# A change to a kernel

A Trainium2 kernel in Tile. Each change is traced through the code before it is run; then its result is given, and at the end why.

## The inputs

From the reference program:

~~~python
D_MODEL = 1024
BATCH = 1
SEQ = 1024
DEPTH = 1
CTX_LEN = 256
GRID_W = 64
D_RNN = 1024
N_LRU_BLOCKS = 16
LRU_BLOCK = D_RNN // N_LRU_BLOCKS
CONV_W = 4
LRU_C = 8.0
N_HEADS = 16
HEAD_DIM = 64
D_NA = N_HEADS * HEAD_DIM
WIN_R = 8
WIN_C = 16
QBLK_C = 16
KBLK_C = 32
ROPE_BASE = 10000.0
N_EXPERTS = 16
D_EXPERT = 2048
EC_CAPACITY = 2
IN_SIZES = (D_RNN, D_RNN, D_NA, D_NA, D_NA, D_MODEL, D_MODEL)
N_IN = sum(IN_SIZES)
EPS = 1e-6
NEG_INF = -1e30
kernel_name = 'hybrid_rglru_natten_ecmoe_dit_layer'
_drawn_inputs = setup_inputs
def setup_inputs(seed: int = 0) -> dict:
    key = jax.random.key(seed)
    ks = jax.random.split(key, 24)
    f32 = jnp.float32
    def nrm(k, shape, fan_in):
        return jax.random.normal(k, shape, f32) * (fan_in ** -0.5)
    def small(k, shape):
        return 0.02 * jax.random.normal(k, shape, f32)
    u = jax.random.uniform(ks[14], (DEPTH, 2, D_RNN), f32, minval=0.9, maxval=0.999)
    p = u ** (1.0 / LRU_C)
    lam = jnp.log(p) - jnp.log1p(-p)
    return {
        'x': jax.random.normal(ks[0], (BATCH, SEQ, D_MODEL), f32),
        'c': jax.random.normal(ks[1], (BATCH, D_MODEL), f32),
        'ctx': jax.random.normal(ks[2], (BATCH, CTX_LEN, D_MODEL), f32),
        'c_ctx': jax.random.normal(ks[3], (D_MODEL,), f32),
        'w_mod': nrm(ks[4], (DEPTH, D_MODEL, 6 * D_MODEL), D_MODEL),
        'b_mod': small(ks[5], (DEPTH, 6 * D_MODEL)),
        'w_in': nrm(ks[6], (DEPTH, D_MODEL, N_IN), D_MODEL),
        'b_in': small(ks[7], (DEPTH, N_IN)),
        'conv_w': nrm(ks[8], (DEPTH, CONV_W, D_RNN), CONV_W),
        'conv_b': small(ks[9], (DEPTH, D_RNN)),
        'lru_wa': nrm(ks[10], (DEPTH, 2, N_LRU_BLOCKS, LRU_BLOCK, LRU_BLOCK), LRU_BLOCK),
        'lru_ba': small(ks[11], (DEPTH, 2, D_RNN)),
        'lru_wi': nrm(ks[12], (DEPTH, 2, N_LRU_BLOCKS, LRU_BLOCK, LRU_BLOCK), LRU_BLOCK),
        'lru_bi': small(ks[13], (DEPTH, 2, D_RNN)),
        'lru_lambda': lam,
        'na_rpb': 0.1 * jax.random.normal(ks[15], (DEPTH, N_HEADS, 2 * WIN_R - 1, 2 * WIN_C - 1), f32),
        'w_proj_rnn': nrm(ks[16], (DEPTH, D_RNN, D_MODEL), D_RNN),
        'w_proj_na': nrm(ks[17], (DEPTH, D_NA, D_MODEL), D_NA),
        'w_out': nrm(ks[18], (DEPTH, D_MODEL, D_MODEL), D_MODEL),
        'w_router': nrm(ks[19], (DEPTH, D_MODEL, N_EXPERTS), D_MODEL),
        'w_exp_gate': nrm(ks[20], (DEPTH, N_EXPERTS, D_MODEL, D_EXPERT), D_MODEL),
        'w_exp_up': nrm(ks[21], (DEPTH, N_EXPERTS, D_MODEL, D_EXPERT), D_MODEL),
        'w_exp_down': nrm(ks[22], (DEPTH, N_EXPERTS, D_EXPERT, D_MODEL), D_EXPERT),
        'final_norm': 1.0 + small(ks[23], (D_MODEL,)),
    }
def setup_inputs(seed=0):
    import zlib
    import numpy as np
    out = dict(_drawn_inputs(seed))
    spreads = {}
    factors = {'lru_ba': 22.211, 'lru_bi': 8.0, 'na_rpb': 23.407, 'final_norm': 8.725}
    for name, (base, spread) in spreads.items():
        noise = np.random.default_rng([zlib.crc32(name.encode()), seed]).standard_normal(out[name].shape)
        drawn = base * np.exp(spread * noise) if base else spread * noise
        out[name] = __import__('jax').numpy.asarray(drawn.astype(out[name].dtype))
    for name, factor in factors.items():
        out[name] = (out[name] * factor).astype(out[name].dtype)
    return out
~~~

## The kernel

This version passes the check below. Parts that the changes do not touch are left out, as marked.

~~~python
from collections import deque
from itertools import chain, repeat
import numpy as np
import concourse.bacc as bacc
import concourse.bass as bass
import concourse.tile as tile
from concourse import mybir
from concourse.bass_utils import run_bass_kernel_spmd
from concourse.masks import make_identity
F32 = mybir.dt.float32
F32R = mybir.dt.float32r
I32 = mybir.dt.int32
# ... lines 13 to 43 left out
SKIP1, SKIP2 = 7, 7
# ... lines 45 to 52 left out
class Stream:
# ... lines 54 to 56 left out
        self.lo_engine, self.held = k.nc.vector, []
# ... lines 58 to 108 left out
        slot = self.pfree.popleft()
        hi = slot[0].tile([128, 2048], F32R, name=slot[1] + "h", tag=slot[1] + "h")
        lo = slot[0].tile([128, 2048], F32R, name=slot[1] + "l", tag=slot[1] + "l")
# ... lines 112 to 125 left out
        self.held = []
    def drop(self):
        later, self.held = self.held[1:], self.held[:1]
        self.release()
        self.held = later
# ... lines 131 to 143 left out
        hi, lo = self.take(hold, most)
        return hi.rearrange("p (k n) -> p k n", k=8), lo.rearrange("p (k n) -> p k n", k=8)
def weave(*gens):
    live = [[0.0, n, g] for n, g in enumerate(gens)]
    while live:
        live.sort(key=lambda e: (e[0], e[1]))
        e = live[0]
        try:
            e[0] = next(e[2])
        except StopIteration:
            live.remove(e)
class Kernel:
    def __init__(self, tc, I, out, dbg=None):
        self.tc, self.nc, self.I, self.out, self.dbg = tc, tc.nc, I, out, dbg or {}
# ... lines 158 to 213 left out
        I = self.I
# ... lines 215 to 266 left out
    def unit(self, out, hi, lo, c0, tok, n, step=None):
# ... lines 268 to 272 left out
    def stage_qkv(self):
        nc, I, S = self.nc, self.I, self.S
# ... lines 275 to 355 left out
        def later(g):
            for k in range(9):
                if k < 8:
                    turn(g, k, "pt")
                if k > 0:
                    fill(g, k - 1)
                yield
# ... lines 363 to 374 left out
        def modulate(i, copy):
            pm = ps.tile([4, 256], F32, name="pt", tag="pt", bufs=2)
            for k in range(8):
                if i in parts:
                    for n, part in enumerate(parts[i]):
# ... lines 380 to 384 left out
        def columns(i):
            a, h = i // 4, i % 4 // 2
            if h not in pcs:
                pcs[h] = ps.tile([128, 4, 2, 4], F32, name="pv", tag="pv", bufs=2)
# ... lines 389 to 421 left out
        units = [ps.tile([128, 512], F32, name="pq", tag="pq", bufs=4) for x in range(2)]
        def products(x, w, ks):
            hi, lo = w
            cs = slice((x % 2) * 128, (x % 2 + 1) * 128)
            for k in ks:
                self.mm3(units[x], hi[:, k, cs], lo[:, k, cs], self.xh[:, k, :512], self.xl[:, k, :512], k == 0, k == 7)
# ... lines 428 to 440 left out
        units += [ps.tile([128, 512], F32, name="pq", tag="pq", bufs=4) for x in range(2)]
# ... lines 442 to 480 left out
            load(1)
            for _ in range(IDLE):
                yield
            for g in range(4):
                acc = pl.tile([128, D], F32, name="macc", tag="macc", bufs=2)
                rows = []
                for n in range(2):
                    rows.append(pl.tile([1, 512], F32, name="mrow", tag="mrow", bufs=2))
                    nc.sync.dma_start(rows[n], I["bmod"][g:g + 1, n * 512:(n + 1) * 512])
                for i in range(4):
                    w = ws.popleft()
                    a = acc[:, i * 256:(i + 1) * 256]
                    nc.vector.tensor_scalar(a, w[:, 0:256], sil_c[:, 0:1], None, op0=ALU.mult)
                    for k in range(1, 8):
                        nc.vector.scalar_tensor_tensor(a, w[:, k * 256:(k + 1) * 256], sil_c[:, k:k + 1], a,
                                                       op0=ALU.mult, op1=ALU.add)
                        if k == 3:
                            yield
                    load(4 * g + i + 2)
                    yield
                for n in range(2):
                    ns = slice(n * 512, (n + 1) * 512)
                    r = rows[n]
                    pm = ps.tile([1, 512], F32, name="pt", tag="pt", bufs=2)
                    nc.tensor.matmul(pm, self.ones, acc[:, ns], start=True, stop=True)
                    nc.vector.tensor_add(r, r, pm)
                    if g == 0:
                        nc.vector.tensor_scalar(r, r, 0.5, None, op0=ALU.mult)
                    elif g == 2:
                        nc.vector.tensor_scalar(r, r, 1.0, None, op0=ALU.add)
                    nc.sync.dma_start(self.d_mod[g:g + 1, ns], r)
                    yield
        side = []
        def beside():
            for s in side:
                next(s, None)
        def evict(which, g, x, pm, n):
            r = p.tile([128, 512], F32, name="qr", tag=f"qr{x}", bufs=2)
            if which == "q":
                nc.scalar.activation(r[:, :n], pm[:, :n], AF.Identity, scale=0.125,
                                     bias=bq8[:, 2 * g + x:2 * g + x + 1])
            else:
                nc.scalar.activation(r[:, :n], pm[:, :n], AF.Identity, bias=self.pk("bk", 2 * g + x))
            return r
        def turned(which, g, a, b, tok, n):
            if tok < SEQ:
                cs, sn = cos[:, tok:tok + n], sin[:, tok:tok + n]
                t1 = p.tile([128, 512], F32, name="t1", tag="t1", bufs=2)
                t2 = p.tile([128, 512], F32, name="t2", tag="t2", bufs=2)
                nc.vector.tensor_mul(t1, a, cs)
                nc.gpsimd.tensor_mul(t2, b, sn)
                nc.vector.tensor_mul(a, a, sn)
                nc.gpsimd.tensor_mul(b, b, cs)
                nc.vector.tensor_sub(t1, t1, t2)
                nc.vector.tensor_add(b, a, b)
                a = t1
            dst = self.d_q if which == "q" else self.d_k
            out_parts(dst, g, 0, a, tok, n)
            out_parts(dst, g, 1, b, tok, n)
        def rotary(which, g, hi, lo, tok, n, steps=(None, None)):
            ab = []
            for x in range(2):
                pm = ps.tile([128, 512], F32, name="pq", tag="pq", bufs=4)
                self.unit(pm[:, :n], hi, lo, x * 128, tok, n, steps[x])
                ab.append(evict(which, g, x, pm, n))
                beside()
            turned(which, g, *ab, tok, n)
        def late(gen, skip):
            steps = chain(repeat(None, skip), gen)
            return lambda: next(steps, None)
        hat(1)
        for k in (4, 5):
            products(0, q, (k,))
            products(1, q, (k,))
            turn(0, k + 2, "pt")
            products(2, kw, (k,))
            products(3, kw, (k,))
            fill(0, k + 2)
        for t in range(8, 10):
            load_x(t, nc.gpsimd)
# ... lines 561 to 566 stand in the diff
        more = rest()
        for x, w in ((0, q), (1, q), (2, kw), (3, kw)):
            for k in (6, 7):
                products(x, w, (k,))
                next(more, None)
            units[x] = evict("qk"[x // 2], 0, x % 2, units[x], 512)
        for g in range(4):
            if g == 0:
                hi, lo = kw
                rotary("q", 0, *q, 512, 512, (lambda: next(more, None),) * 2)
# ... lines 577 to 583 stand in the diff
                nc.gpsimd.dma_start(bv, raw(I["bv"], 0, [[0, 128], [1, D]]))
                side = [mod_rows()]
                rotary("k", 0, hi, lo, 1024, 256)
            else:
                hi, lo = S.take8()
                for tok in (0, 512):
                    rotary("q", g, hi, lo, tok, 512)
                hi, lo = S.take8()
                for tok, n in ((0, 512), (512, 512), (1024, 256)):
                    rotary("k", g, hi, lo, tok, n)
            hi, lo = S.take8()
            for t2 in range(5):
                pm = ps.tile([128, 2, 256], F32, name="pv", tag=("pv", "pt")[t2 % 2], bufs=2)
                for u in range(2):
                    t = 2 * t2 + u
                    for k in range(8):
                        xs = slice(t * 128, (t + 1) * 128)
                        self.mm3(pm[:, u, :], self.xh[:, k, xs], self.xl[:, k, xs], hi[:, k, :], lo[:, k, :],
                                 k == 0, k == 7)
                o = pl.tile([128, 2, 256], F32, name="vo", tag="vo", bufs=4)
                nc.vector.tensor_add(o, pm, bv[:, None, g * 256:(g + 1) * 256].to_broadcast([128, 2, 256]))
                nc.sync.dma_start(raw(self.d_v, 2 * t2 * 128 * D + g * 256, [[D, 128], [128 * D, 2], [1, 256]]), o)
                beside()
        for s in side:
            for _ in s:
                pass
        cps.__exit__(None, None, None)
        cpl.__exit__(None, None, None)
        cp.__exit__(None, None, None)
    def softplus_neg(self, pool):
        nc = self.nc
        lam = self.pk("lam")
        n = 16
        t = pool.tile([128, NT], F32, name="xc", tag="xc", bufs=1)
        a, e, z, z2, acc = (t[:, i * n:(i + 1) * n] for i in range(5))
        nc.vector.tensor_scalar(a, lam, -1.0, None, op0=ALU.mult)
        nc.vector.tensor_tensor(a, a, lam, op=ALU.max)
        nc.scalar.activation(e, a, AF.Exp, scale=-1.0)
        nc.vector.tensor_scalar(z, e, 2.0, None, op0=ALU.add)
        nc.vector.reciprocal(z, z)
        nc.vector.tensor_mul(z, z, e)
        nc.vector.tensor_mul(z2, z, z)
        nc.vector.memset(acc, 1.0 / 17)
        for m in (15, 13, 11, 9, 7, 5, 3, 1):
            nc.vector.tensor_mul(acc, acc, z2)
            nc.vector.tensor_scalar(acc, acc, 1.0 / m, None, op0=ALU.add)
        nc.vector.tensor_mul(acc, acc, z)
        nc.vector.tensor_scalar(a, lam, -1.0, 0.0, op0=ALU.mult, op1=ALU.max)
        nc.vector.scalar_tensor_tensor(acc, acc, 2.0, a, op0=ALU.mult, op1=ALU.add)
        cneg = self.const.tile([128, n], F32, name="cneg")
        cpos = self.const.tile([128, n], F32, name="cpos")
        nc.vector.tensor_scalar(cneg, acc, -4.0, None, op0=ALU.mult)
        nc.vector.tensor_scalar(cpos, acc, 4.0, None, op0=ALU.mult)
        return cneg, cpos
    def stage_lru(self):
        nc, I, S = self.nc, self.I, self.S
        tgp, ctg = self.open_("tgp", side="right", bufs=1)
        last, clast = self.open_("lru3", side="right", bufs=1)
        p, cp = self.open_("lru2", side="right", bufs=1)
        first, cfirst = self.open_("lru1", side="right", bufs=1)
        ps, cps = self.open_("psl", bufs=1, space=PSUM)
        cneg, cpos = self.softplus_neg(first)
        for a, b in (("lba", "lbi"), ("bgr", "bgn")):
            v = self.par[:, _cols[a][0]:_cols[b][1]]
            nc.vector.tensor_scalar(v, v, 0.5, None, op0=ALU.mult)
        lwr = [(last, first)[i].tile([128, 4, 128], F32, name=f"lwr{i}") for i in range(2)]
        for t in lwr:
            nc.gpsimd.memset(t, 0.0)
        lat, ctx = slice(CTX, NT), slice(0, CTX)
        T = {}
        def proj():
            done, ntg = 0.0, 0
            def both():
                hi, lo = S.take()
                return hi.rearrange("p (k n) -> p k n", k=8), lo.rearrange("p (k n) -> p k n", k=8)
            def inputs(j):
                nonlocal done
                assert j == 0 or ("conv", j - 1) in T
                lw = lwr[j % 2]
                for b in range(2):
# ... lines 664 to 710 left out
            for kind, j in LRU_ORDER:
                yield from (inputs(j) if kind == "in" else gates(j))
# ... lines 713 to 730 left out
        def chain():
# ... lines 732 to 734 left out
            for j in range(9):
                if j == 8:
                    yield from tail(7, hsum, done, step)
# ... lines 738 to 767 left out
                for d in range(2):
# ... lines 769 to 772 left out
                    for i, o in enumerate((tr, ti)):
# ... lines 774 to 813 left out
        cfirst.__exit__(None, None, None)
        cp.__exit__(None, None, None)
        clast.__exit__(None, None, None)
        ctg.__exit__(None, None, None)
        self.c_xn.__exit__(None, None, None)
    def stage_attn(self):
        nc, I, S = self.nc, self.I, self.S
        self.hip2, self.c_hip2 = self.open_("hip2", side="right", bufs=1)
        p, cp = self.open_("attn", side="right", bufs=1)
        po, cpo = self.open_("attno", side="right", bufs=1)
        pk, cpk = self.open_("attnk", side="right", bufs=1)
        pb, cpb = self.open_("attnb", side="right", bufs=1)
        pl, cpl = self.open_("attnl", side="right", bufs=1)
        ps, cps = self.open_("psa", bufs=1, space=PSUM)
        L = {}
        def load_head(h):
            if h >= HEADS:
                return
            pool = pl if h % 4 < 2 else pk
            q = pool.tile([128, SEQ], F32R, name="q", tag="q", bufs=2)
            nc.sync.dma_start(q.bitcast(F32), self.d_q[h].bitcast(F32))
            ks = []
            for part in range(2):
                t = pool.tile([128, NT], F32R, name=f"k{part}", tag=f"k{part}", bufs=2)
                nc.sync.dma_start(t.bitcast(F32), self.d_k[h, part].bitcast(F32))
                ks.append(t)
            L["h", h] = (q, ks)
        def load_v(h):
            if h < HEADS:
                v = (po if h % 4 else pb).tile([128, 10, 128], F32, name="v", tag="v")
                nc.sync.dma_start(v, raw(self.d_v, (h // 2) * 128, [[D, 128], [128 * D, 10], [1, 128]]))
                L["v", h // 2] = v
        def load_bias(h):
            if h < HEADS:
                b = (pb if h % 4 < 2 else po).tile([128, BCOLS], F32, name="bias", tag=f"bias{h % 4}")
                nc.sync.dma_start(b, self.I["bias"][h])
                L["b", h] = b
        def keys(s):
            if s == 0:
                return 256, 0, 512, ((256, 0, 256), (512, SEQ, 256)), (0, 1, 8, 9)
            if s == 7:
                return 256, 896, 512, ((256, SEQ, 256), (512, 6 * 128, 256)), (8, 9, 6, 7)
            return 256, 256, 640, ((256, SEQ, 256), (512, (s - 1) * 128, 384)), (8, 9, s - 1, s, s + 1)
        units = [(pr, s, i) for pr in range(8) for s in range(8) for i in range(2)]
        state = {}
        def score(n):
            pr, s, i = units[n]
            h = 2 * pr + i
            q, ks = L["h", h]
            b = L["b", h]
            c0, b0, w, segs, tiles = keys(s)
            sp = ps.tile([128, 1024], F32, name="sp", tag="sp", bufs=2)
            for a, k0, m in segs:
                for part in range(2):
                    nc.tensor.matmul(sp[:, a:a + m], q[:, s * 128:(s + 1) * 128], ks[part][:, k0:k0 + m],
                                     start=part == 0, stop=part == 1)
            e = p.tile([128, 640], F32, name="e", tag="e", bufs=5)
            mx = p.tile([128, 4], F32, name="mx", tag="mx", bufs=6)
            nc.vector.tensor_tensor_reduce(e[:, :w], sp[:, c0:c0 + w], b[:, b0:b0 + w], 1.0, -3.0e38,
                                           op0=ALU.add, op1=ALU.max, accum_out=mx[:, 0:1])
            nc.vector.tensor_scalar(mx[:, 1:2], mx[:, 0:1], -1.0, None, op0=ALU.mult)
            state[n] = [e, mx]
        def expo(n):
            w = keys(units[n][1])[2]
            e, mx = state[n]
            nc.scalar.activation(e[:, :w], e[:, :w], AF.Exp, bias=mx[:, 1:2], accum_out=mx[:, 2:3])
        def scale(n):
            pr, s, i = units[n]
            w = keys(s)[2]
            e, mx = state[n]
            nc.vector.reciprocal(mx[:, 3:4], mx[:, 2:3])
            nc.vector.tensor_scalar(e[:, :w], e[:, :w], mx[:, 3:4], None, op0=ALU.mult)
        def turn(n):
            pr, s, i = units[n]
            w = keys(s)[2]
            e, mx = state[n]
            pt = ps.tile([128, 640], F32, name="pt", tag="pt", bufs=1)
            for c in range(w // 128):
                nc.tensor.transpose(pt[:, c * 128:(c + 1) * 128], e[:, c * 128:(c + 1) * 128], self.ident)
            et = p.tile([128, 640], F32, name="et", tag="et", bufs=5)
# ... lines 894 to 913 stand in the diff
                lo = po.tile([128, 512], F32R, name="yol", tag="yol", bufs=1)
                nc.vector.tensor_sub(lo, pv, hi)
                for d, t in zip(self.d_yn, (hi, lo)):
                    nc.gpsimd.dma_start(d[pr, :, (s // 4) * 512:(s // 4 + 1) * 512].bitcast(F32), t.bitcast(F32))
        def attend():
            load_head(0)
            load_head(1)
            load_bias(0)
            load_bias(1)
            load_v(0)
            N = len(units)
            for n in range(N + 6):
                if n < N:
                    h = units[n][0] * 2 + 2
                    if n % 16 == 2:
                        load_head(h)
                    if n % 16 == 4:
                        load_bias(h)
                        load_bias(h + 1)
                    if n % 16 == 6:
                        load_head(h + 1)
                    if n % 16 == 8:
                        load_v(h)
                    if n == N - 10:
                        cpl.__exit__(None, None, None)
                        cpb.__exit__(None, None, None)
                        self.ring2, self.c_ring2 = self.open_("ring2", bufs=1)
                    if n == N - 1:
                        self.yn = {0: self.fetch_y(0)}
                    score(n)
                yield n
                if 0 <= n - BEHIND < N:
                    turn(n - BEHIND)
                if 0 <= n - 5 < N:
                    values(n - 5)
                if n < N:
                    expo(n)
                if 0 <= n - 1 < N:
                    scale(n - 1)
        def project():
            def fetch(hf):
                ys = []
                for part, d in zip("hl", self.d_yr):
                    ys.append(self.halves(part))
                    for i, t in enumerate(ys[-1]):
                        nc.sync.dma_start(t.bitcast(F32), raw(d.bitcast(F32), i * 4 * 128 * SEQ + hf * 512,
                                                              [[SEQ, 128], [128 * SEQ, 4], [1, 512]]))
                return ys
            tgs = {}
            def fetch_gate(hf, j):
                if hf < 2:
                    tgs[hf, j] = p.tile([128, 512], F32, name="tgl", tag="tgl", bufs=2)
                    nc.sync.dma_start(tgs[hf, j], self.d_tgr[j, :, hf * 512:(hf + 1) * 512])
            fetch_gate(0, 0)
            yh, yl = fetch(0)
            for hf in range(2):
                cs = slice(hf * 512, (hf + 1) * 512)
                for i in range(4):
                    hi, lo = S.take8(most=0)
                    more = S.split_by(4)
                    for x in range(2):
                        j = 2 * i + x
                        xs = slice(x * 128, (x + 1) * 128)
                        tg = tgs.pop((hf, j))
                        fetch_gate(hf + (j + 1) // 8, (j + 1) % 8)
                        pm = ps.tile([128, 512], F32, name="pr", tag="pr", bufs=1)
                        for k in range(8):
                            yield
                            self.mm3(pm, hi[:, k, xs], lo[:, k, xs], yh[k // 4][:, k % 4], yl[k // 4][:, k % 4],
                                     k == 0, k == 7)
                            if k % 4 == 2:
                                next(more, None)
                        m = po.tile([128, 512], F32, name="m1", tag="m1", bufs=2)
                        nc.vector.scalar_tensor_tensor(m, tg, 1.0, pm, op0=ALU.add, op1=ALU.mult)
                        nc.gpsimd.dma_start(self.d_m1[j, :, cs], m)
                    for _ in more:
                        pass
                if hf == 0:
                    yh, yl = fetch(1)
                yield
        count, products = 0, project()
        for n in attend():
            if n == 0:
                next(products)
            due = min(64, (n - P0) * 64 // P1) + max(0, min(64, (n - P2) * 64 // P3))
# ... lines 999 to 1004 stand in the diff
        cpk.__exit__(None, None, None)
        cpo.__exit__(None, None, None)
        cp.__exit__(None, None, None)
    def fetch_y(self, hf):
        ys = [], []
        for i in range(2):
            for part, (d, y) in enumerate(zip(self.d_yn, ys)):
                name = f"ring2{2 * i + part}"
                t = self.ring2.tile([128, 2048], F32R, name=name, tag=name).rearrange("p (k n) -> p k n", k=4)
                self.nc.sync.dma_start(t.bitcast(F32), raw(d.bitcast(F32), i * 4 * 128 * SEQ + hf * 512,
                                                           [[SEQ, 128], [128 * SEQ, 4], [1, 512]]))
                y.append(t)
        return ys
    def stage_merge(self):
        nc, I, S = self.nc, self.I, self.S
        self.sel, self.c_sel = self.open_("select", side="right", bufs=1)
        rt, self.c_route = self.open_("route", side="right", bufs=1)
        self.rt = rt
        p, cp = self.open_("merge", bufs=1)
        mix, c_mix = self.open_("mix", side="right", bufs=1)
        ps, cps = self.open_("psm", bufs=1, space=PSUM)
        wr = self.par[:, _cols["wr"][0]:_cols["wr"][1]].rearrange("p (k e) -> p k e", k=8)
        room = self.sel.tile([128, 2048], F32, name="sel")
        def some(n):
            some.at += n
            return room[:, some.at - n:some.at]
        some.at = 0
        aff = some(128).rearrange("p (s e) -> p s e", s=8)
        self.An = p.tile([16, SEQ], F32, name="An")
        self.one = some(128)
        nc.gpsimd.memset(self.one, 1.0)
        xts, rstds, rows = {}, {}, {}
        ss = some(16).rearrange("p (s i) -> p s i", s=8)
        S.part_slots(self.hip2, "x0", "x1")
        nc.scalar.preload_act_table_set("natural_log_exp_and_others")
        wide = rt.tile([128, 512], F32, name="wide", tag="wide")
        nc.gpsimd.dma_start(wide[:, :256].rearrange("p (i n) -> p i n", i=2), I["tiles"])
        tiles = some(128).bitcast(BF16).rearrange("p (i n) -> p i n", i=2)
        nc.gpsimd.tensor_copy(tiles.rearrange("p i n -> p (i n)"), wide[:, :256])
        mr = p.tile([128, 512], F32, name="r", tag="r", bufs=2)[:16, :128]
        nc.gpsimd.dma_start(mr, raw(self.d_mod, D, [[128, 16], [1, 128]]))
        wr2 = p.tile([128, 8, 16], F32, name="wr2")
        cst = some(16)
        self.mod2 = mc = self.pk("convw")[:, :16]
        wsh = some(16)
        def router(step):
            pt = ps.tile([128, 16], F32, name="pa", tag="pa", bufs=1)
            if step == 0:
                nc.tensor.transpose(pt, mr, self.ident[:16, :16])
                nc.vector.tensor_copy(mc, pt)
                nc.vector.tensor_mul(wr2, wr, mc[:, 0:8, None].to_broadcast([128, 8, 16]))
                nc.vector.tensor_reduce(wsh, wr2.rearrange("p k e -> p e k"), axis=AX.X, op=ALU.add)
                nc.vector.tensor_mul(wr2, wr, mc[:, 8:16, None].to_broadcast([128, 8, 16]))
            else:
                nc.tensor.matmul(pt, self.one, wsh, start=True, stop=True)
                nc.vector.tensor_copy(cst, pt)
        def load_x(s, eng):
            xts[s] = p.tile([128, D + 16], F32, name="xt", tag="xt", bufs=4)
            eng.dma_start(xts[s][:, :D], I["x"][s])
        def load_row():
            rows["g1"] = p.tile([128, D], F32, name="row_g1")
            nc.scalar.dma_start(rows["g1"], raw(self.d_mod, 0, [[0, 128], [1, D]]))
        def add_up(s, i2, pm, eng):
            ns = slice(i2 * 512, (i2 + 1) * 512)
            r = p.tile([128, 512], F32, name="r", tag="r", bufs=2)
            nc.vector.tensor_mul(r, pm, rows["g1"][:, ns])
            given("dve", 0.7 + 0.7 * (eng is nc.vector))
            eng.tensor_add(xts[s][:, ns], xts[s][:, ns], r)
        def squares(s, i2):
            junk = p.tile([128, 512], BF16, name="junk", tag="junk", bufs=1)
            nc.scalar.activation(junk, xts[s][:, i2 * 512:(i2 + 1) * 512], AF.Square, scale=D ** -0.5,
                                 accum_out=ss[:, s, i2:i2 + 1])
            if i2 == 1:
                nc.scalar.dma_start(self.strip(self.d_acc, s), xts[s][:, :D])
        def roots(s, n):
            v, y, t = (p.tile([128, n], F32, name=f"rs{i}", tag=f"rs{i}_{n}", bufs=2) for i in range(3))
            nc.vector.scalar_tensor_tensor(v, ss[:, s:s + n, 0], EPS, ss[:, s:s + n, 1], op0=ALU.add, op1=ALU.add)
            nc.scalar.activation(t, v, AF.Ln)
            nc.scalar.activation(y, t, AF.Exp, scale=-0.5)
            roots2[s] = (n, v, y, t)
# ... lines 1085 to 1101 left out
            pt = ps.tile([128, 4, 128], F32, name="pt", tag="pt", bufs=2)
# ... lines 1103 to 1163 left out
        def ordered(x, y, ds):
            for n, d in enumerate(ds):
# ... lines 1166 to 1170 left out
        def merged(out, a, b, tmp):
            nc.vector.tensor_tensor(out, a, b[:, ::-1], op=ALU.max)
            yield 0.3
            yield from ordered(out, tmp, (64, 32, 16, 8, 4, 2, 1))
# ... lines 1175 to 1183 left out
        def sorted_pair(s, out):
            half = halves.pop(s)
            yield from top(both[:, :64], half[:, :64], 64)
# ... lines 1187 to 1200 left out
            yield from ordered(out, both, (32, 16, 8, 4, 2, 1))
        def select():
# ... lines 1203 to 1211 left out
            yield from top(w[1], w[0], CAP)
# ... lines 1213 to 1224 left out
            yield from merged(w[0], lists[0], lists[1], w[1])
            yield from merged(w[0], lists[2], lists[3], lists[0])
            yield from merged(w[0], w[1], lists[0], lists[1])
            while 5 not in ready:
                yield LAG
            yield from sorted_pair(4, pair)
            ready.add("pair")
            yield from merged(w[0], pair[:, :128], pair[:, 128:], lists[0])
            yield from merged(w[0], lists[0], lists[1], lists[2])
# ... lines 1234 to 1240 left out
        def steps():
            while work["dve"] < work["pe"] + AHEAD:
                r = next(chosen, LAG)
# ... lines 1244 to 1249 left out
        def later(n, f, *a):
            todo.setdefault(now[0] + n, []).append((f, a))
# ... lines 1252 to 1265 left out
        def mixed(hf, n, hi, lo, x, mh, ml):
# ... lines 1267 to 1286 left out
            if hf == 1 and j < 7:
                later(1, parts, m1, j, mh, ml)
# ... lines 1289 to 1294 left out
        def product(pm, i, t, hi, lo, mh, ml, ks=range(8)):
# ... lines 1296 to 1301 left out
        for hf in range(2):
# ... lines 1303 to 1322 left out
            if hf == 0:
                for i in range(4):
                    hi, lo = S.take8(most=0)
                    for t in range(4):
# ... lines 1327 to 1334 left out
                        if i % 2 == 1:
                            add_up(t, i // 2, pms[t], nc.gpsimd)
                            later(2, squares, t, i // 2)
# ... lines 1338 to 1346 left out
                later(2, roots, 0, 4)
                later(3, roots_b, 0)
                for s in range(4):
                    for i2 in range(2):
                        later(s + 1, turn_x, s, i2)
                        later(s + 2, logits, s, i2)
                    later(s + 3, softmax, s)
                    later(s + 4, softmax_b, s)
                    later(s + 6, turn_an, s)
                    later(3 * s + 5, normed, s)
                    later(3 * s + 5, store, s)
                    later(3 * s + 9, load_x, s + 4, nc.sync)
                later(7, ready.add, 3)
        S.slots(self.ring2, *(f"ring2{i}" for i in range(4)))
        ws = []
        for t in range(4):
            s = 4 + t
            for i in range(4):
# ... lines 1365 to 1381 left out
                if i % 2 == 1:
                    add_up(s, i // 2, pm, nc.vector if i == 3 else nc.gpsimd)
                    if t < 3 or i == 1:
                        later(1, squares, s, i // 2)
                        later(1 if i == 3 else 2, turn_x, s, i // 2)
                if i == 3:
                    later(0 if t == 3 else 1, logits, s, 0)
                    if t < 3:
                        later(1, roots, s, 1)
                        later(2, logits, s, 1)
                        later(2, roots_b, s)
                        later(3, softmax, s)
                        later(3, softmax_b, s)
                        if s == 5:
                            later(A1, turn, 4)
                            later(A2, turn_b, 4)
                            later(A2, ready.add, s)
                        later(5, turn_an, s)
                        later(6, normed, s)
                        later(6, store, s)
                tick(last=t == 3 and i == 3)
        def between(n):
            for _ in range(n):
                next(chosen, None)
# ... lines 1406 to 1429 left out
        while "pair" not in ready:
            next(chosen)
# ... lines 1432 to 1440 left out
        self.places(ps, some, tau, tiles, lists[1], w[1], pair[:, :128], pair[:, 128:])
# ... lines 1442 to 1463 left out
    def places(self, ps, some, tau, tiles, gt, w, eq, v):
# ... lines 1465 to 1471 left out
        nc.tensor.matmul(pc, tiles[:, 1], cnt_b, start=True, stop=False)
        nc.tensor.matmul(pc[:, 1:2], tiles[:, 0], cnt_b[:, 0:1], start=False, stop=True)
# ... lines 1474 to 1484 left out
    def stage_experts(self):
        nc, I, S, rt = self.nc, self.I, self.S, self.rt
# ... lines 1487 to 1502 left out
            pl = ps.tile([128, 2], F32, name="pt", tag="pt", bufs=2)
# ... lines 1504 to 1529 left out
                pt = ps.tile([128, 4, 128], F32, name="pt", tag="pt", bufs=2)
# ... lines 1531 to 1554 left out
        for e in range(NEXP):
# ... lines 1556 to 1560 left out
                pt = ps.tile([128, 4, 128], F32, name="pt", tag="pt", bufs=2)
# ... lines 1562 to 1611 left out
            if e == NEXP - 1:
                break
# ... lines 1614 to 1640 left out
    def stage_final(self, p, po, gate, g2):
# ... lines 1642 to 1645 left out
        def squares(i):
            rows = [self.mine] if i == 4 else [self.tails[i][:, a] for a in range(2)]
            n = len(rows)
            for a, x in enumerate(rows):
# ... lines 1650 to 1694 left out
def body(tc, I, out, dbg=None):
# ... lines 1696 to 1742 left out
def prep(x, c, ctx, c_ctx, w_mod, b_mod, w_in, b_in, conv_w, conv_b, lru_wa, lru_ba, lru_wi, lru_bi, lru_lambda,
# ... lines 1744 to 1747 left out
    off = {n: i * D for i, n in enumerate(("yg", "xr", "q", "k", "v", "gr", "gn"))}
    qc, kc = _qk_columns(off["q"]), _qk_columns(off["k"])
    qkv = []
# ... lines 1751 to 1776 left out
    same = p[:, None] % 16 == p[None, :] % 16
    tiles = np.stack([same, same & (p[:, None] // 16 < p[None, :] // 16)], 1).astype(np.float32)
    return {
        "tiles": tiles, "x": np.ascontiguousarray(A(x)[0].reshape(16, 8, 8, D).transpose(1, 0, 2, 3)).reshape(8, 128, D), "ctx": A(ctx)[0], "pk": packed,
# ... lines 1781 to 1793 left out
    I = {n: nc.dram_tensor(n, a.shape, mybir.dt.from_np(a.dtype), kind="ExternalInput").ap() for n, a in ins.items()}
# ... lines 1795 to 1799 left out
~~~

## The check

Each version is built for the chip and then run in the instruction-level simulator with its race detector on. The run must end, and the outputs must be finite and agree with the reference within bounds. A version can fail by a data race, a semaphore race, a deadlock, NaN or inf, wrong values, a read of memory that it has not written, or a refusal by the build. The simulator fills memory that was never written with NaN and refuses most reads of bytes that still belong to an earlier tile. Tile gives a tile its slot at its first write; tiles of one tag take their slots in the order in which the code first writes them, while other ready work may be reordered; a deadlock over slots is found when the kernel is built.

## Change 1, to the kernel above

~~~diff
--- before.py
+++ after.py
@@ -561,6 +561,8 @@
         def rest():
             yield from later(1)
             hat(2)
+            yield
+            yield from later(2)
             for x in (0, 2):
                 turned("qk"[x // 2], 0, units[x], units[x + 1], 0, 512)
                 yield
@@ -577,7 +579,7 @@
                 S.drop()
                 S.load()
                 S.split(1)
-                rotary("k", 0, hi, lo, 512, 512, (late(later(2), SKIP2),) * 2)
+                rotary("k", 0, hi, lo, 512, 512, (lambda: next(more, None),) * 2)
                 cst.__exit__(None, None, None)
                 pl, cpl = self.open_("qkvl", bufs=1)
                 bv = pl.tile([128, D], F32, name="bv")
@@ -894,20 +896,22 @@
             nc.scalar.copy(et[:, :w], pt[:, :w])
             state[n] = et
         def values(n):
-            if n % 2 == 0:
+            if n % 4 < 3:
                 return
             pr, s, i = units[n]
-            if s % 4 == 0:
+            if s % 4 == 1:
                 L["pv"] = ps.tile([128, 512], F32, name="pv", tag="pv", bufs=1)
             pv = L["pv"]
             v = L["v", pr]
-            tiles = keys(s)[4]
-            for c, t in enumerate(tiles):
-                for j in range(2):
-                    nc.tensor.matmul(pv[j * 64:(j + 1) * 64, (s % 4) * 128:(s % 4 + 1) * 128],
-                                     v[:, t, j * 64:(j + 1) * 64], state[n - 1 + j][:, c * 128:(c + 1) * 128],
-                                     start=c == 0, stop=c == len(tiles) - 1)
-            del state[n - 1], state[n]
+            for s_ in (s - 1, s):
+                m = n - 3 + 2 * (s_ - s + 1)
+                tiles = keys(s_)[4]
+                for c, t in enumerate(tiles):
+                    for j in range(2):
+                        nc.tensor.matmul(pv[j * 64:(j + 1) * 64, (s_ % 4) * 128:(s_ % 4 + 1) * 128],
+                                         v[:, t, j * 64:(j + 1) * 64], state[m + j][:, c * 128:(c + 1) * 128],
+                                         start=c == 0, stop=c == len(tiles) - 1)
+                del state[m], state[m + 1]
             if s % 4 == 3:
                 hi = po.tile([128, 512], F32R, name="yoh", tag="yoh", bufs=1)
                 nc.scalar.copy(hi, pv)
@@ -999,6 +1003,8 @@
             while count < due:
                 next(products, None)
                 count += 1
+                if count % 8 == 0:
+                    break
         for _ in products:
             pass
         cps.__exit__(None, None, None)
~~~

### Trace

1. The diff, hunk by hunk.
 - `rest()` gains a `yield` and `yield from later(2)` between `hat(2)` and the two `turned` calls. It touches the PSUM tag `pt` (2 bufs), `xh`/`xl` for group 2, and the moment at which `units` (tags `qr0`, `qr1`, 2 bufs each) are read.
 - The steps of `rotary("k", 0, ..., 512, 512)` now advance `more` instead of `late(later(2), SKIP2)`.
 - `values` acts on one unit in four and covers two values of `s`. It touches `state`, tag `et` (5 bufs), `pv` (1 bank) and `v`.
 - The loop that advances `products` breaks when `count % 8 == 0`.

2. The sequence of `more`, counted by its `next` calls. `later(g)` yields nine times: call 1 does turn 0, calls 2 to 8 do turn k and fill k-1, and call 9 does fill 7. The product loop makes 4 x 2 = 8 calls, which reaches fill(1, 6). Call 9 does fill(1, 7). Call 10 now runs `hat(2)`, calls 11 to 19 run `later(2)`, call 20 runs `turned("q")`, call 21 runs `turned("k")`, and call 22 finds the end.

3. How many calls follow? The body of `unit` is left out. The old `late(later(2), SKIP2)` skipped 7 steps and needed 9, and it had to finish in two units, which fits 8 steps a unit, 16 per `rotary`. The q rotary then makes calls 9 to 24 and the k rotary has 16 further. The end at call 22 lies inside the q rotary. Had a unit fewer steps, for example 4, the k rotary would still carry the count to 24.

4. Does each reader of `xh` follow its writer? The q rotary on tokens 512 to 1023 needs fill(1, 7), which call 9 does, the first step of its first unit. That is as before. The k rotary on tokens 1024 to 1279 needs group 2. Call 19 does fill(2, 7), before `rotary("k", 0, hi, lo, 1024, 256)`. The x tiles 8 and 9 are loaded by `load_x(t, nc.gpsimd)` ahead of `rest()`, and `hat(2)` precedes `later(2)`. Then `cst.__exit__` comes after the k rotary, so group 2 work that may use that pool is traced before it closes.

5. Tag `qr0`. `evict` gives `qr0` to units[0] (first) and units[2] (second); `qr1` goes to units[1] and units[3]. After unit 0 of the q rotary, `evict` writes the third `qr0` tile. By step 3 that stands after call 16, while `turned("q", 0, units[0], ...)` is at call 20. Before the change, it was call 10, ahead of that eviction. So the third tile now asks for a slot whose holder has readers later in the code. Is this a deadlock?

6. Follow the needs. The third `qr0` write waits for the readers of units[0]: `tensor_mul(t1, a, cs)`, `tensor_mul(a, a, sn)`, `tensor_add(b, a, b)`. Those need units[0] and units[1], both evicted in the product loop, the rotary tables, and `t1`/`t2`. The tags `t1` and `t2` are first written by this `turned` and only later by the rotary's own, so their order does not point back. Nothing there needs the third `qr0` tile or its PSUM source. The transposes for group 2 need `pt`, which the fills free. The q rotary's first `pq` tile is held until that eviction, but its second takes units[1]'s freed bank. No cycle closes in the printed lines; the blocked ScalarE copy is passed over while the ready `turned` work is placed. The tags inside `out_parts`, `fill` and `hat` are left out; they would have to tie back to that eviction to do harm. The cost is a stall.

7. The other `qr` tiles: the third `qr1` follows unit 1, whose steps are calls 17 to 24, so both `turned` calls 20 and 21 precede it. The fourth pair is written in the k rotary and needs units[2] and units[3], released by call 21. Were a unit only 4 steps, the third `qr1` and the fourth `qr0` too would be late, but again without a need pointing back.

8. Data of `units`: `rest` reads `units[x]` at run time of the generator. At call 20 all four entries have been replaced by SBUF tiles in the product loop. The raw PSUM tiles are not read by GpSimd's `tensor_mul(t2, b, sn)`; that operand is the evicted `b`.

9. `values` by hand. Unit index is 16·pr + 2·s + i. n = 3 gives s = 1, i = 1: `pv` is taken, s_ = 0 gives m = 0, reading state[0] and [1]; s_ = 1 gives m = 2, reading [2] and [3]. n = 7 gives s = 3: m = 4 and 6, then the eviction with columns 0 to 511 all written. n = 67 (pr 4, s 1) gives m = 64 and 66. n = 127 (pr 7, s 7) gives m = 124 and 126; 127 % 4 is 3, so nothing is left over. `keys(s_)[4]` has four or five tiles, and `e` chunks match: w is 512 or 640.

10. PSUM accumulation in `pv`. The Trainium skill's PSUM page says that a first matmul clears bits of the bank over the written quadrants only, not data. j = 0 writes partitions 0 to 63 and j = 1 writes 64 to 127, so the two interleaved groups use disjoint quadrants. The group for s_ = s begins after that for s - 1 ended, so cleared bits there do no harm to finished columns. The sums are unchanged.

11. `et` has 5 bufs. `values(n - 5)` now holds four tiles, m-3 to m. `BEHIND` is in a left-out line; tiles turned before the call reach m + 5 - BEHIND. With BEHIND 4 five are live, which fits; with 3 it is six, with 2 seven. In the latter cases the copy into `et` for m + 2 waits for the matmuls of `values(m)`. Do these need that copy? They need `et` up to m, `v` and `pv`. For BEHIND 3 the PE has its transposes of m + 2 done and goes on to the matmuls. For BEHIND 2 the transposes of m + 3 wait for `pt`, and they are traced before the matmuls. No cycle with BEHIND 4 or 3. `state[m..]` holds `et` for any BEHIND up to 5, since `turn` comes before `values` in an iteration.

12. Lifetimes of `v`. The last use of pair pr is values(16pr + 15) at n = 16pr + 20. `load_v` into the same pool comes at n = 16pr + 24. `cpb` closes at n = 118; pair 6 ends at n = 116. Pair 7 has h = 14, in `po`. `fetch_y(0)` at n = 127 reads pair 7's first half, stored from values(119) at n = 124. These dates are those of the old code.

13. The `break`. With count 8 the loop leaves, and the next n enters again with `count < due`. Only pacing changes, and `for _ in products: pass` drains the rest. The tiles of `project` are handed on within its own code order. P0 to P3 are left out, but no index uses them.

14. Weighing. No wrong index, unwritten read or unordered pair was found. The riskiest new access is the third `qr0` write traced ahead of the `turned` that reads units[0]; it is closed by `turned("qk"[x // 2], 0, units[x], units[x + 1], 0, 512)` needing only tiles evicted earlier. A slot deadlock there or at `et` remains the main residual. The forecast is a pass, with some slower stretches.

Verdict before the run: it passes the check (chance of passing: 73 in 100).

### Result

The version deadlocked.

~~~text
DeadlockException: Deadlock detected!
Tile qr_721 (needed by I-722, InstActivation from kernel.py::520) is waiting for a slot of tag 'qr0' of pool 'qkv' (bufs=2); all of that tag's slots are held by qr_557, qr_609.
Tile pt_737 (needed by I-738, InstMatmult from kernel.py::331) is waiting for a slot of tag 'pt' (without tag= or offset=, a tile's tag is its name) of pool 'psq' (bufs=2); all of that tag's slots are held by pt_714, pt_727.
If the tiles on a line above must be live at the same time, raise bufs= for their tag or give some of them another tag.
  line 1802, in kernel: with tile.TileContext(nc) as tc:
~~~

## Trying a fix

Step 5 found the late access, and step 6 wrongly called it harmless. `qr_721` is the third `qr0` tile, the `evict` after unit 0 of the q rotary. `qr_557` and `qr_609` are units[0] and units[2]. If `unit` steps eight times, that evict follows call 16, while `turned` on units[0] is traced at call 20, behind `later(2)`. The second line names `pt_737`: `pt_714` and `pt_727` hold both `pt` slots, so the turns of `later(2)` are stuck too. Likely their left-out fills queue behind the blocked I-722 on ScalarE, and `turned` queues behind those fills. The added `yield from later(2)` ahead of the loop set this off. A repair must trace both `turned` calls before that evict; moving `later(2)` behind them does so and keeps it in `rest()`, whereas more `qr0` buffers would cost space.

~~~diff
--- before.py
+++ after.py
@@ -562,9 +562,8 @@
             yield from later(1)
             hat(2)
-            yield
-            yield from later(2)
             for x in (0, 2):
                 turned("qk"[x // 2], 0, units[x], units[x + 1], 0, 512)
                 yield
+            yield from later(2)
         more = rest()
         for x, w in ((0, q), (1, q), (2, kw), (3, kw)):
~~~

The `turned` calls return to calls 10 and 11, ahead of the third `qr0` write, so its slot has no reader left later in the code. `later(2)` takes calls 12 to 20, and the k rotary offers further calls before tokens 1024 to 1279 are read. The main risk is a second deadlock at `et`: four tiles wait for `values`, and with `BEHIND` 2 seven would be asked of five buffers. With 3 or 4 it should hold, so a pass is likelier. Chance of passing: 73 in 100.

The patched version passed the check.

The run confirms that the patched order builds and passes in the simulator; it was not run on a chip. The patch cures the inversion and gives up the change's place for `turned` behind `later(2)`. "A repair must trace both `turned` calls before that evict" is too strong: the third `qr0` write needs only the q one. Eight steps a unit, and the fills queueing behind ScalarE, were guesses at left-out lines. `BEHIND` stays unknown.

## Why change 1 failed

The rule, from the message and the code, is that a tag with `bufs=2` must not be asked for a third tile ahead of the work that frees the first, when that work cannot be placed until the blocked write has gone. Here the way to it leads through the fills of `later(2)`.

Before the change these lines were protected by their order: `turned` on `units[0]` and `units[1]` stood at call 10, directly after `hat(2)`, and the third `qr0` tile came after it. `later(2)` then ran beside the k rotary, behind both.

Step 6 did not place the fills of `later(2)` against the blocked eviction. On eight steps a unit, call 16 leaves one `pt` transpose without its `fill`. Call 17 writes a second tile before it does that `fill`, and call 18 asks for a third before the next one. These fills and `turned` all stand behind the blocked eviction in code order. The message names the two full tags, not the link between them; that link depends on the left-out `fill` and is inferred.

On a chip. The build stops while the instructions are being ordered, so no program exists and nothing reaches a chip.

The trace in hindsight. Step 6 closed the inversion of step 5 with "the blocked ScalarE copy is passed over while the ready `turned` work is placed". That assumed reordering past a blocked instruction without limit, and so its "No cycle closes" and "The cost is a stall" were false. Step 7 relied on the same closure for units of four steps. Of `pt` it said merely that "the fills free" it, without asking where those fills stand.

The printed `later` shows it: `turn(g, k, "pt")` comes before `fill(g, k - 1)`, so each `pt` tile is read one call after it is written. Step 5 itself noted that `turned` had stood at call 10, ahead of the eviction. That lost margin deserved to carry the forecast. Step 14 repeated step 6's false closure and kept the deadlock only as a residual.

The `et` question of step 11 is not in the message. The patched version leaves that code alone and passed.

To carry over. When a change moves the readers of a tile later in the code, count the new tiles of its tag written before them against `bufs`. If the held tiles and the new ones together exceed `bufs`, do not rely on the scheduler to lift the readers over other work, such as transposes whose evictions are also traced after the blocked write.
